# A change to a kernel

A Trainium2 kernel in Tile. Each change is traced through the code before it is run; then its result is given, and at the end why.

## The inputs

From the reference program:

~~~python
D_MODEL = 1024
BATCH = 1
SEQ = 1024
DEPTH = 1
HEAD_DIM = 64
ATTN_Q_HEADS = D_MODEL // (2 * HEAD_DIM)
ATTN_KV_HEADS = ATTN_Q_HEADS // 4
ATTN_GROUP = ATTN_Q_HEADS // ATTN_KV_HEADS
ATTN_WIDTH = ATTN_Q_HEADS * HEAD_DIM
KV_WIDTH = ATTN_KV_HEADS * HEAD_DIM
WINDOW = 128
BLOCK = 128
ROPE_THETA = 500000.0
ROT_DIM = HEAD_DIM // 4
RWKV_HEADS = D_MODEL // (2 * HEAD_DIM)
RWKV_WIDTH = RWKV_HEADS * HEAD_DIM
DECAY_RANK = 64
ICLR_RANK = 64
GATE_RANK = 128
N_BRANCH = 2
D_FF = 4 * D_MODEL
PLE_DIM = 256
NORM_EPS = 1e-6
GN_EPS = 64e-5
O_Q = 0
O_K = O_Q + ATTN_WIDTH
O_V = O_K + KV_WIDTH
O_RWKV = O_V + KV_WIDTH
RWKV_COLS = 3 * RWKV_WIDTH + DECAY_RANK + ICLR_RANK + GATE_RANK
O_GATE = O_RWKV + RWKV_COLS
IN_COLS = O_GATE + N_BRANCH * D_MODEL
kernel_name = 'hybrid_swa_rwkv7_encoder'
_drawn_inputs = setup_inputs
def setup_inputs(seed: int = 0) -> dict:
    key = jax.random.key(seed)
    ks = jax.random.split(key, 32)
    f32 = jnp.float32
    L = DEPTH
    def nrm(k, shape, scale):
        return jax.random.normal(k, shape, f32) * scale
    def gain(k, shape):
        return 1.0 + 0.05 * jax.random.normal(k, shape, f32)
    return {
        'x': nrm(ks[0], (BATCH, SEQ, D_MODEL), 1.0),
        'p': nrm(ks[1], (DEPTH, BATCH, SEQ, PLE_DIM), 1.0),
        'norm_mix': gain(ks[2], (L, D_MODEL)),
        'w_in': nrm(ks[3], (L, D_MODEL, IN_COLS), D_MODEL ** -0.5),
        'shift_mu': jax.random.uniform(ks[4], (L, RWKV_COLS), f32),
        'q_norm': gain(ks[5], (L, HEAD_DIM)),
        'k_norm': gain(ks[6], (L, HEAD_DIM)),
        'sink': nrm(ks[7], (L, ATTN_Q_HEADS), 0.5),
        'w0': jax.random.uniform(ks[8], (L, 2, RWKV_WIDTH), f32, minval=-6.0, maxval=1.0),
        'w2': nrm(ks[9], (L, 2, DECAY_RANK, RWKV_WIDTH), 0.1),
        'a0': nrm(ks[10], (L, 2, RWKV_WIDTH), 0.5),
        'a2': nrm(ks[11], (L, 2, ICLR_RANK, RWKV_WIDTH), ICLR_RANK ** -0.5),
        'g2': nrm(ks[12], (L, GATE_RANK, RWKV_WIDTH), GATE_RANK ** -0.5),
        'k_k': 0.85 + 0.05 * jax.random.normal(ks[13], (L, RWKV_WIDTH), f32),
        'k_a': gain(ks[14], (L, RWKV_WIDTH)),
        'r_k': nrm(ks[15], (L, 2, RWKV_HEADS, HEAD_DIM), 0.1),
        'lnx_w': gain(ks[16], (L, RWKV_WIDTH)),
        'lnx_b': nrm(ks[17], (L, RWKV_WIDTH), 0.02),
        'w_up_attn': nrm(ks[18], (L, ATTN_WIDTH, D_MODEL), ATTN_WIDTH ** -0.5),
        'w_up_rwkv': nrm(ks[19], (L, RWKV_WIDTH, D_MODEL), RWKV_WIDTH ** -0.5),
        'w_out': nrm(ks[20], (L, D_MODEL, D_MODEL), D_MODEL ** -0.5),
        'norm_ffn': gain(ks[21], (L, D_MODEL)),
        'w_ff1': nrm(ks[22], (L, D_MODEL, D_FF), D_MODEL ** -0.5),
        'w_ff2': nrm(ks[23], (L, D_FF, D_MODEL), D_FF ** -0.5),
        'norm_ple': gain(ks[24], (L, D_MODEL)),
        'w_ple_gate': nrm(ks[25], (L, D_MODEL, D_MODEL), D_MODEL ** -0.5),
        'w_ple': nrm(ks[26], (L, PLE_DIM, D_MODEL), PLE_DIM ** -0.5),
    }
def setup_inputs(seed=0):
    import zlib
    import numpy as np
    out = dict(_drawn_inputs(seed))
    spreads = {}
    factors = {'q_norm': 8.0,
     'k_norm': 8.0,
     'sink': 8.0,
     'w2': 4.656,
     'k_k': 3.871,
     'k_a': 3.558,
     'lnx_w': 3.877,
     'lnx_b': 8.0,
     'norm_ple': 26.988}
    for name, (base, spread) in spreads.items():
        noise = np.random.default_rng([zlib.crc32(name.encode()), seed]).standard_normal(out[name].shape)
        drawn = base * np.exp(spread * noise) if base else spread * noise
        out[name] = __import__('jax').numpy.asarray(drawn.astype(out[name].dtype))
    for name, factor in factors.items():
        out[name] = (out[name] * factor).astype(out[name].dtype)
    return out
~~~

## The kernel

This version passes the check below. Parts that the changes do not touch are left out, as marked.

~~~python
from contextlib import ExitStack
import numpy as np
import concourse.bass as bass
import concourse.tile as tile
from concourse import mybir
from concourse._compat import with_exitstack
F32 = mybir.dt.float32
F32R = mybir.dt.float32r
AF = mybir.ActivationFunctionType
ALU = mybir.AluOpType
AX = mybir.AxisListType
PSUM = bass.MemoryType.PSUM
DRAM = bass.MemoryType.DRAM
P = 128
T = 1024
DM = 1024
NT = T // P
KT = DM // P
C = 64
NCH = T // C
NP = 4
NH = 8
ND = 2
FF = 4096
PLE = 256
O_RWKV = 768
O_GATE = 2560
EPS = 1e-6
LOW = 1000000
X1AT = 5
FILL = (96, 6, 6, 8, 10, 10, 10)
GN_EPS = 64e-5
W_SCALE = -0.5 * float(np.exp(np.float64(-0.5)))
PC = {}
# ... lines 35 to 38 left out
NPC = _n
def shape_constants():
    i = np.arange(P)
    one = np.zeros((P, P), np.float32)
    one[(i[:, None] // 64) == (i[None, :] // 64)] = 1.0
    gm = np.zeros((P, ND, P), np.float32)
    s = i[:, None] % 64
    t = i[None, :] % 64
    strict = i[None, :] < 64
    gm[:, 0] = np.where(strict, s < t, s <= t)
    gm[:, 1] = np.where(strict, s > t, s >= t)
    band = np.zeros((P, 3, P), np.float32)
    band[:, 0] = np.where(i[None, :] >= i[:, None], 0.0, -1e30)
    band[:, 2] = np.where(i[None, :] <= i[:, None], 0.0, -1e30)
    inv = np.power(np.float32(500000.0), -np.arange(8, dtype=np.float32) * np.float32(2.0) / np.float32(16))
    ang = np.arange(T, dtype=np.float32)[:, None] * inv[None, :].astype(np.float32)
    cs = np.stack([np.cos(ang), np.sin(ang)], 1).astype(np.float32)
    cs = cs.reshape(NT, P, 2, 8).transpose(1, 0, 2, 3)
    scan = np.ones((P, NCH, C), np.float32)
    scan[:, :, 0] = 0.0
    c = {
        "ident": np.eye(P, dtype=np.float32),
        "one": one,
        "gmask": gm,
# ... lines 63 to 67 left out
def lay_out(inputs):
# ... lines 69 to 81 left out
    out["qkn"] = np.ascontiguousarray(np.concatenate([np.tile(a["q_norm"], 8), np.tile(a["k_norm"], 2), a["sink"]])[None])
# ... lines 83 to 89 left out
def block_kernel(ctx: ExitStack, tc: tile.TileContext, I: dict, out: bass.AP, dbg=None):
    nc = tc.nc
    dbg = dbg or {}
    def dump(name, src):
        if name in dbg:
            nc.sync.dma_start(dbg[name], src)
    def pool(stack, name, bufs=1, **kw):
        return stack.enter_context(tc.tile_pool(name=name, bufs=bufs, reuse_waits="tile", **kw))
    G = pool(ctx, "glob")
    DR = pool(ctx, "dram", space=DRAM)
    def const(name, shape):
        t_ = G.tile(shape, F32, name=name)
        nc.sync.dma_start(t_, I[name])
        return t_
    ra_d = DR.tile([ND, NCH, P, NP, P], F32, name="ra_d")
    bk_d = DR.tile([ND, NCH, P, NP, P], F32, name="bk_d")
    v_d = DR.tile([T, NH * 64], F32, name="v_d")
    sg_d = DR.tile([P, T], F32, name="sg_d")
    bv_d = DR.tile([NP, P, T], F32, name="bv_d")
    at_d = DR.tile([P, NP, T], F32, name="at_d")
    g_d = DR.tile([2 * KT, P, T], F32, name="g_d")
    mg_d = DR.tile([KT, P, T], F32, name="mg_d")
    kT_d = DR.tile([P, 2, 2, T], F32R, name="kT_d")
    qT_d = DR.tile([NT, P, NH, P], F32R, name="qT_d")
    va_d = DR.tile([T, P], F32, name="va_d")
    neghalf = G.tile([P, 1], F32, name="neghalf")
    nc.vector.memset(neghalf, -0.5)
    def rstd_of(pl, ss, n, width, eps):
        ms = pl.tile([P, width], F32, name="ms", tag="rs_ms")
        nc.vector.tensor_scalar(out=ms, in0=ss, scalar1=1.0 / n, scalar2=eps, op0=ALU.mult, op1=ALU.add)
        r = pl.tile([P, width], F32, name="rstd", tag="rs_r")
        nc.gpsimd.tensor_tensor(out=r, in0=ms, in1=neghalf.broadcast_to([P, width]), op=ALU.pow)
        return r
    def split(hi, lo, src, lo_eng=None):
        nc.scalar.copy(hi, src)
        (lo_eng or nc.vector).tensor_tensor(out=lo, in0=src, in1=hi.bitcast(F32), op=ALU.subtract)
    def load_w(pl, tag, src, n, bufs=2, sbufs=2, lo_eng=None, stag=None, parts=1):
        k = src.shape[1]
        hi = pl.tile([P, k, n], F32R, name="whi", tag=tag + "_hi", bufs=bufs)
        lo = pl.tile([P, k, n], F32R, name="wlo", tag=tag + "_lo", bufs=bufs)
        step = k // parts
        for i in range(0, k, step):
            st = pl.tile([P, step, n], F32, name="wst", tag=stag or tag + "_st", bufs=sbufs)
            nc.sync.dma_start(st, src[:, i:i + step])
            split(hi[:, i:i + step], lo[:, i:i + step], st, lo_eng or nc.gpsimd)
        return hi, lo
    def mm3_steps(ps, pairs):
        n = len(pairs)
        for i, (ah, al, bh, bl) in enumerate(pairs):
            nc.tensor.matmul(ps, ah, bh, start=(i == 0), stop=False)
            yield
            nc.tensor.matmul(ps, ah, bl, start=False, stop=False)
            yield
            nc.tensor.matmul(ps, al, bh, start=False, stop=(i == n - 1))
            if i < n - 1:
                yield
    def mm3(ps, pairs):
        n = len(pairs)
        for i, (ah, al, bh, bl) in enumerate(pairs):
            nc.tensor.matmul(ps, ah, bh, start=(i == 0), stop=False)
            nc.tensor.matmul(ps, ah, bl, start=False, stop=False)
            nc.tensor.matmul(ps, al, bh, start=False, stop=(i == n - 1))
    def norm_tile(pl, xt, gain, t):
        xs = pl.tile([P, DM], F32, name="xs", tag="nt_xs")
        ss = pl.tile([P, 1], F32, name="ss", tag="nt_ss")
        nc.scalar.activation(out=xs, in_=xt, func=AF.Square, accum_out=ss)
        r = rstd_of(pl, ss, DM, 1, EPS)
        nc.vector.scalar_tensor_tensor(out=xs, in0=xt, scalar=r, in1=gain, op0=ALU.mult, op1=ALU.mult)
        return xs
    def transpose_steps(pp, tag, xs, hi_of, lo_of, nk=KT):
        for q in range(0, nk, 4):
            w = min(4, nk - q)
            tp = pp.tile([P, 4, P], F32, name="tp", tag=tag, bufs=2)
            for j in range(w):
                nc.tensor.transpose(tp[:, j, :], xs[:, (q + j) * P:(q + j + 1) * P], ident)
            split(hi_of(q, w), lo_of(q, w), tp[:, 0:w, :])
            yield
    def transpose_split(*a, **kw):
        for _ in transpose_steps(*a, **kw):
            pass
    sY, sH1, sH0, sW, sQ, sMM = (ExitStack() for _ in range(6))
    PY = pool(sY, "y", side="right")
    PH1 = pool(sH1, "hT1", side="right")
    PH0 = pool(sH0, "hT0")
    Hh, Hl = [None, None], [None, None]
    for i, ph in ((1, PH1), (0, PH0)):
        Hh[i] = ph.tile([P, KT, 512], F32R, name=f"hh{i}")
        Hl[i] = ph.tile([P, KT, 512], F32R, name=f"hl{i}")
    w_in = I["w_in"].rearrange("(k p) n -> p k n", p=P)
    def proj(c0):
        hi, lo = load_w(PW, "w", w_in[:, :, c0:c0 + P], P, parts=2)
        res = []
        for h in range(2):
            ps = PMM.tile([P, 512], F32, name="mm", tag="mm", bufs=3)
            mm3(ps, [(hi[:, k, :], lo[:, k, :], Hh[h][:, k, :], Hl[h][:, k, :]) for k in range(KT)])
            res.append(ps)
        return res
    def gates(h, pp, **kw):
        for m in range(2 * KT):
            c0 = O_GATE + m * P
            hi, lo = load_w(PWG, "gw", w_in[:, :, c0:c0 + P], P, sbufs=3, parts=2)
            ps = pp.tile([P, 512], F32, name="gmm", **kw)
            yield from mm3_steps(ps, [(hi[:, k, :], lo[:, k, :], Hh[h][:, k, :], Hl[h][:, k, :]) for k in range(KT)])
            th = PWG.tile([P, 512], F32, name="gth", bufs=2)
            nc.scalar.activation(out=th, in_=ps, func=AF.Tanh, scale=0.5)
            nc.sync.dma_start(g_d[m, :, 512 * h:512 * h + 512], th)
            yield
    QW = pool(sQ, "wqkv")
    PMM = pool(sMM, "psA", space=PSUM)
    with ExitStack() as s0:
        A0 = pool(s0, "x0", bufs=2)
        PT0 = pool(s0, "ps0", space=PSUM)
        xts, wq = [], []
        def load_x(t, eng):
            xt = A0.tile([P, DM], F32, name="xt", tag="xt", bufs=4)
            eng.dma_start(xt, I["x"][t * P:(t + 1) * P, :])
            xts.append(xt)
        def load_wq(k, eng):
            st = QW.tile([P, 768], F32, name="wqs", bufs=3)
            eng.dma_start(st, w_in[:, k, 0:768])
            hi = QW.tile([P, 768], F32R, name=f"wqh{k}")
            lo = QW.tile([P, 768], F32R, name=f"wql{k}")
            split(hi, lo, st, nc.vector)
            wq.append((hi, lo))
        load_x(0, nc.sync)
        ident = const("ident", [P, P])
        gain = A0.tile([P, DM], F32, name="gain", bufs=1)
        nc.scalar.dma_start(gain, I["gains"][0:1, :].partition_broadcast(P))
        def normed(t):
            xs = norm_tile(A0, xts[t], gain, t)
            h, tq = divmod(t, 4)
            tsl = slice(tq * P, (tq + 1) * P)
            return transpose_steps(
                PT0, "tp0", xs,
                lambda q, w: Hh[h][:, q:q + w, tsl],
                lambda q, w: Hl[h][:, q:q + w, tsl],
            )
        for _ in normed(0):
            pass
        for k in range(KT):
            load_wq(k, nc.sync)
            if k == X1AT:
                load_x(1, nc.sync)
        cs = QW.tile([P, NT, 2, 8], F32, name="cs")
        nc.sync.dma_start(cs, I["cs"])
        qkn = QW.tile([P, 648], F32, name="qkn")
        nc.sync.dma_start(qkn, I["qkn"].partition_broadcast(P))
        for t in range(2, NT):
            load_x(t, nc.sync)
        gqk = qkn[:, 0:640].rearrange("p (h d) -> p h d", d=64)
        NQK = NH + 2
        parts = []
        def heads(t):
            q2, k4 = parts[t]
            qkT = QW.tile([P, NH + 4, P], F32R, name="qkT", bufs=1)
            for q in range(3):
                tp = PT0.tile([P, 4, P], F32, name="qtp", tag="tp0", bufs=2)
                for j in range(4):
                    src = q2[:, 4 * q + j, :, :] if q < 2 else k4[:, j // 2, j % 2, :, :]
                    nc.tensor.transpose(tp[:, j, :], src.bitcast(F32), ident)
                nc.scalar.copy(qkT[:, 4 * q:4 * q + 4, :], tp)
                yield
            nc.gpsimd.dma_start(qT_d[t], qkT[:, 0:NH, :])
            nc.gpsimd.dma_start(kT_d[:, :, :, t * P:(t + 1) * P], qkT[:, NH:NH + 4, :].rearrange("p (a b) t -> p a b t", a=2))
        for t in range(NT):
            tps = normed(t + 1) if t + 1 < NT else iter(())
            hps = heads(t - 2) if t > 1 else iter(())
            order = {0: tps, 1: hps, 3: tps, 4: hps, 6: hps}
            h, tq = divmod(t, 4)
            tsl = slice(tq * P, (tq + 1) * P)
            qkv = QW.tile([P, 768], F32, name="qkv", bufs=2)
            pss = [PT0.tile([P, 384], F32, name="psq", bufs=3) for _ in range(2)]
            for k in range(KT):
                ah, al = Hh[h][:, k, tsl], Hl[h][:, k, tsl]
                for g in range(2):
                    gs = slice(384 * g, 384 * g + 384)
                    nc.tensor.matmul(pss[g], ah, wq[k][0][:, gs], start=(k == 0), stop=False)
                    nc.tensor.matmul(pss[g], ah, wq[k][1][:, gs], start=False, stop=False)
                    nc.tensor.matmul(pss[g], al, wq[k][0][:, gs], start=False, stop=(k == KT - 1))
                next(order.get(k, iter(())), None)
            for it in (tps, hps):
                for _ in it:
                    pass
            for g in range(2):
                nc.scalar.copy(qkv[:, 384 * g:384 * g + 384], pss[g])
            nc.sync.dma_start(va_d[t * P:(t + 1) * P, :], qkv[:, 640:768])
            qk = qkv[:, 0:640].rearrange("p (h d) -> p h d", d=64)
            qn = QW.tile([P, NQK, 64], F32, name="qn", bufs=1)
            nc.scalar.activation(out=qn, in_=qk, func=AF.Square)
            ss = QW.tile([P, NQK], F32, name="ss2", bufs=1)
            nc.vector.tensor_reduce(out=ss, in_=qn, axis=AX.X, op=ALU.add)
            nc.vector.tensor_scalar(out=ss, in0=ss, scalar1=1.0 / 64, scalar2=EPS, op0=ALU.mult, op1=ALU.add)
            r = QW.tile([P, NQK], F32, name="r2", bufs=1)
            nc.gpsimd.tensor_tensor(out=r, in0=ss, in1=neghalf.broadcast_to([P, NQK]), op=ALU.pow)
            qn = QW.tile([P, NQK, 64], F32, name="qn", bufs=1)
# ... lines 285 to 289 left out
            u = [QW.tile([P, NQK, 8], F32, name=f"u{i}", bufs=1) for i in range(4)]
# ... lines 291 to 296 left out
            q2 = QW.tile([P, NH, 2, 64], F32R, name="q2", bufs=3)
            nc.scalar.copy(q2[:, :, 0, :], qn[:, 0:NH])
            nc.vector.tensor_tensor(out=q2[:, :, 1, :], in0=qn[:, 0:NH], in1=q2[:, :, 0, :].bitcast(F32), op=ALU.subtract)
            k4 = QW.tile([P, 2, 2, 2, 64], F32R, name="k4", bufs=3)
            kt = qn[:, NH:NH + 2]
            for j in range(2):
                nc.scalar.copy(k4[:, :, 0, j, :], kt)
                nc.vector.tensor_tensor(out=k4[:, :, 1, j, :], in0=kt, in1=k4[:, :, 0, 0, :].bitcast(F32), op=ALU.subtract)
            parts.append((q2, k4))
        for t in (NT - 2, NT - 1):
            for _ in heads(t):
                pass
    sQ.close()
    PW = pool(sW, "wA", side="right")
    kT = PY.tile([P, 2, 2, T], F32R, name="kT", tag="yk")
    nc.gpsimd.dma_start(kT, kT_d)
    one = const("one", [P, P])
    gmask = const("gmask", [P, ND, P])
    pc = G.tile([P, NPC], F32, name="pc")
    nc.sync.dma_start(pc, I["pc"])
    one64 = G.tile([P, P], F32, name="one64")
    nc.vector.tensor_scalar_mul(one64, one, 1.0 / 64)
    Dt = G.tile([P, ND, NP, NCH], F32, name="Dt")
    def col(name, j):
        return pc[:, PC[name] + j:PC[name] + j + 1]
    with ExitStack() as s1:
        A1 = pool(s1, "prep")
        PX = pool(s1, "psx", space=PSUM)
        omm = A1.tile([P, 14], F32, name="omm")
        hmu = A1.tile([P, 14], F32, name="hmu")
# ... lines 327 to 329 left out
        hb = A1.tile([P, 16], F32, name="hb")
        w00 = PC["w0"]
        nc.vector.tensor_scalar_mul(hb, pc[:, w00:w00 + 16], 0.5)
        hka = A1.tile([P, 4], F32, name="hka")
        oka = A1.tile([P, 4], F32, name="oka")
        nc.vector.tensor_scalar_mul(hka, pc[:, PC["k_a"]:PC["k_a"] + 4], 0.5)
        nc.vector.tensor_scalar(out=oka, in0=hka, scalar1=-1.0, scalar2=1.0, op0=ALU.mult, op1=ALU.add)
        wa2 = A1.tile([P, ND, 512], F32, name="wa2")
        nc.sync.dma_start(wa2, I["wa2"])
        scan = A1.tile([P, T], F32, name="scan")
        nc.sync.dma_start(scan, I["scan"])
        def shifted(c0, mi):
            pss = proj(c0)
            zr = A1.tile([P, T + 2], F32, name="zr", bufs=2)
            nc.vector.memset(zr[:, 0:1], 0.0)
            nc.vector.memset(zr[:, T + 1:T + 2], 0.0)
            zc = z = A1.tile([P, T], F32, name="z", bufs=4)
            for h in range(2):
                nc.scalar.copy(zr[:, 1 + 512 * h:513 + 512 * h], pss[h])
                nc.scalar.activation(out=zc[:, 512 * h:512 * h + 512], in_=pss[h], func=AF.Copy, scale=omm[:, mi:mi + 1])
            sm = A1.tile([P, T], F32, name="sm", bufs=1)
            nc.gpsimd.tensor_tensor(out=sm, in0=zr[:, 0:T], in1=zr[:, 2:T + 2], op=ALU.add)
            nc.vector.scalar_tensor_tensor(out=z, in0=sm, scalar=hmu[:, mi:mi + 1], in1=zc, op0=ALU.mult, op1=ALU.add)
            return z
        wl = A1.tile([P, T], F32, name="wl")
        z = shifted(O_RWKV + 1536, 12)
        dump("z12", z)
        nc.scalar.activation(out=wl[0:64, :], in_=z[0:64, :], func=AF.Tanh)
        nc.scalar.copy(wl[64:128, :], z[64:128, :])
        z = shifted(O_RWKV + 1664, 13)
        sg = A1.tile([P, T], F32, name="sg", tag="th", bufs=2)
        nc.scalar.activation(out=sg, in_=z, func=AF.Tanh, scale=0.5)
# ... lines 362 to 364 left out
        def lora(d, p, rows, bias_col):
            th = A1.tile([P, T], F32, name="th", bufs=2)
            for h in range(2):
                ps = PX.tile([P, 512], F32, name="px", tag="px", bufs=3)
                nc.tensor.matmul(ps, wa2[rows, d, p * P:(p + 1) * P], wl[rows, 512 * h:512 * h + 512], start=True, stop=True)
                nc.scalar.activation(out=th[:, 512 * h:512 * h + 512], in_=ps, func=AF.Tanh, scale=0.5, bias=hb[:, bias_col:bias_col + 1])
            return th
        def add_bonus(p, rk, vz):
            bv = A1.tile([P, T], F32, name="bv", tag="vt", bufs=1)
            for h in range(2):
                hs = slice(512 * h, 512 * h + 512)
                ps = PX.tile([P, 512], F32, name="px", tag="px", bufs=3)
                nc.tensor.matmul(ps, one, rk[:, hs], start=True, stop=True)
                nc.vector.tensor_tensor(out=bv[:, hs], in0=ps, in1=vz[:, hs], op=ALU.mult)
            nc.sync.dma_start(bv_d[p], bv)
        bonus = None
        for p in range(NP):
            kz = shifted(O_RWKV + 512 + p * P, 4 + p)
            rz = shifted(O_RWKV + p * P, p)
            if bonus:
                add_bonus(*bonus)
            vz = shifted(O_RWKV + 1024 + p * P, 8 + p)
            kk = A1.tile([P, T], F32, name="kk", bufs=1)
            ri = A1.tile([P, T], F32, name="ri", tag="sm", bufs=1)
            sq = A1.tile([P, T], F32, name="sq", tag="th", bufs=2)
            nc.scalar.activation(out=sq, in_=kz, func=AF.Square, scale=col("k_k", p))
            for h in range(2):
                hs = slice(512 * h, 512 * h + 512)
                ps = PX.tile([P, 512], F32, name="px", tag="px", bufs=3)
# ... lines 394 to 400 left out
            for d in range(ND):
                th = lora(d, p, slice(0, 64), d * NP + p)
                nc.vector.tensor_scalar(out=th, in0=th, scalar1=W_SCALE, scalar2=W_SCALE, op0=ALU.mult, op1=ALU.add)
                sl = slice(None) if d == 0 else slice(None, None, -1)
                nc.vector.tensor_tensor_scan(out=th[:, sl], data0=scan, data1=th[:, sl], initial=0.0, op0=ALU.mult, op1=ALU.add)
                Lc = th.rearrange("p (c t) -> p c t", t=C)
                E = A1.tile([P, NCH, C + 1], F32, name="E", bufs=1)
                Ei = A1.tile([P, NCH, C], F32, name="Ei", bufs=1)
# ... lines 409 to 415 left out
                nc.scalar.activation(out=Ei, in_=Lc, func=AF.Exp, scale=-1.0)
                sl = slice(None) if d == 0 else slice(None, None, -1)
                nc.vector.tensor_copy(Dt[:, d, p, sl], E2[:, :, last])
                ra = A1.tile([P, NCH, 2, C], F32, name="ra", bufs=1)
                bk = A1.tile([P, NCH, 2, C], F32, name="bk", bufs=1)
                def ch(x):
                    return x.rearrange("p (c t) -> p c t", t=C)
# ... lines 423 to 425 left out
                kd = A1.tile([P, T], F32, name="kd", bufs=1)
# ... lines 427 to 432 left out
                if d == 0:
                    rk = A1.tile([P, T], F32, name="rk", bufs=1)
# ... lines 435 to 437 left out
                    nc.gpsimd.tensor_tensor(out=rk, in0=rk, in1=rz, op=ALU.mult)
                nc.sync.dma_start(ra_d[d, :, :, p, :].rearrange("c q x -> q c x"), ra.rearrange("q c a t -> q c (a t)"))
                nc.sync.dma_start(bk_d[d, :, :, p, :].rearrange("c q x -> q c x"), bk.rearrange("q c a t -> q c (a t)"))
                if d == 0:
                    vt = A1.tile([P, NT, P], F32, name="vt", bufs=1)
                    for q in range(2):
                        tp = PX.tile([P, 4, P], F32, name="vtp", tag="vtp", bufs=2)
                        for j in range(4):
                            nc.tensor.transpose(tp[:, j, :], vz[:, (4 * q + j) * P:(4 * q + j + 1) * P], ident)
                        nc.scalar.copy(vt[:, 4 * q:4 * q + 4, :], tp)
                    nc.sync.dma_start(v_d[:, p * P:(p + 1) * P].rearrange("(t q) c -> q t c", q=P), vt)
            bonus = (p, rk, vz)
        add_bonus(*bonus)
    sW.close()
    sMM.close()
    sFL = ExitStack()
    PFL = pool(sFL, "psfill", space=PSUM)
    sPG = ExitStack()
    PWG = pool(sPG, "wG", side="right")
    with ExitStack() as s2:
        A2 = pool(s2, "att")
        PA = pool(s2, "psatt", space=PSUM)
        band = A2.tile([P, 3, P], F32, name="band")
        nc.sync.dma_start(band, I["band"])
        V = A2.tile([P, NT, P], F32, name="V")
# ... lines 463 to 465 left out
        sink = A3.tile([P, NH], F32, name="sink")
        nc.sync.dma_start(sink, I["qkn"][:, 640:648].partition_broadcast(P))
        nsink = A3.tile([P, NH], F32, name="nsink")
        nc.vector.tensor_scalar_mul(nsink, sink, -1.0)
        for n in range(NT):
            qT = A3.tile([P, NH, P], F32R, name="qT", bufs=2)
            nc.gpsimd.dma_start(qT, qT_d[n])
            k0, k1 = max(n - 1, 0), min(n + 2, NT)
            nk = k1 - k0
            b0 = k0 - (n - 1)
            pTs = []
            for kv in range(2):
                hs = slice(4 * kv, 4 * kv + 4)
                mx = A3.tile([P, 4], F32, name="mx", bufs=2)
                nm = A3.tile([P, 4], F32, name="nm", bufs=2)
                sums = A3.tile([P, 4], F32, name="sums", bufs=2)
                es = A3.tile([P, 4], F32, name="es", bufs=2)
                sm = A3.tile([P, 4, 3 * P], F32, name="smk", bufs=2)
                for h in range(4):
                    sc = PA.tile([P, nk * P], F32, name="sc", tag="sc", bufs=2)
                    for j in range(2):
                        nc.tensor.matmul(sc, qT[:, 4 * kv + h, :], kT[:, kv, j, k0 * P:k1 * P], start=(j == 0), stop=(j == 1))
                    nc.vector.tensor_tensor_reduce(
                        out=sm[:, h, 0:nk * P], in0=sc, in1=band[:, b0:b0 + nk, :].rearrange("p b t -> p (b t)"), scale=1.0,
                        scalar=-3.0e38, op0=ALU.add, op1=ALU.max, accum_out=mx[:, h:h + 1])
                nc.vector.scalar_tensor_tensor(out=nm, in0=mx, scalar=-0.125, in1=nsink[:, hs], op0=ALU.mult, op1=ALU.min)
                nc.vector.tensor_tensor(out=es, in0=sink[:, hs], in1=nm, op=ALU.add)
                nc.scalar.activation(out=es, in_=es, func=AF.Exp)
                for h in range(4):
                    nc.scalar.activation(out=sm[:, h, 0:nk * P], in_=sm[:, h, 0:nk * P], func=AF.Exp, scale=0.125, bias=nm[:, h:h + 1],
                                         accum_out=sums[:, h:h + 1])
                nc.vector.tensor_tensor(out=es, in0=es, in1=sums, op=ALU.add)
                nc.vector.reciprocal(es, es)
                pT = A3.tile([P, 3, 4, P], F32, name="pT", bufs=3)
                pTs.append(pT)
                for h in range(4):
                    nc.vector.tensor_scalar_mul(sm[:, h, 0:nk * P], sm[:, h, 0:nk * P], es[:, h:h + 1])
                    pt = PA.tile([P, 3, P], F32, name="pt", tag="tp", bufs=3)
                    for j in range(nk):
                        nc.tensor.transpose(pt[:, j, :], sm[:, h, j * P:(j + 1) * P], ident)
                    if h % 2 == 0:
                        nc.vector.tensor_copy(pT[:, 0:nk, h, :], pt[:, 0:nk, :])
                    else:
                        nc.scalar.copy(pT[:, 0:nk, h, :], pt[:, 0:nk, :])
            po = PA.tile([P, 4, P], F32, name="po", tag="po", bufs=1)
            for j in range(nk):
                for kv in range(2):
                    nc.tensor.matmul(po[kv * 64:kv * 64 + 64], V[:, k0 + j, kv * 64:kv * 64 + 64], pTs[kv][:, j, :, :], start=(j == 0), stop=(j == nk - 1))
            at = A3.tile([P, 4, P], F32, name="at", bufs=1)
            nc.scalar.copy(at, po)
            nc.sync.dma_start(at_d[:, :, n * P:(n + 1) * P], at)
            if n == 0:
# ... lines 518 to 520 left out
        with tc.high_priority(offset=-LOW):
            for _ in gates(0, PFL, tag="fill", bufs=2):
                pass
    sH0.close()
    y = PY.tile([P, NP, T], F32, name="y", tag="yk")
    sB, sPB = ExitStack(), ExitStack()
    PB = pool(sPB, "psB", space=PSUM)
    sR, sE, sU = ExitStack(), ExitStack(), ExitStack()
    epi = {}
    wua = I["w_up_attn"].rearrange("(a k p) n -> a p k n", a=2, p=64)
    def beside():
        yield from gates(1, PFL, tag="fill", bufs=2)
        sPG.close()
        sH1.close()
        epi["RWA"] = pool(sR, "rwA", side="right")
        epi["E"] = pool(sE, "epi", side="right")
        UA = pool(sU, "ua", side="right")
        for h in range(2):
            hs = slice(512 * h, 512 * h + 512)
            aTh = UA.tile([P, NP, 512], F32R, name="aTh", bufs=1)
            aTl = UA.tile([P, NP, 512], F32R, name="aTl", bufs=1)
            for k in range(NP):
                at = UA.tile([P, 512], F32, name="atl", bufs=2)
                nc.sync.dma_start(at, at_d[:, k, hs])
                split(aTh[:, k, :], aTl[:, k, :], at)
            for m in range(KT):
                st = UA.tile([P, NP, P], F32, name="wust", bufs=1)
                for a in range(2):
                    nc.sync.dma_start(st[a * 64:a * 64 + 64], wua[a][:, :, m * P:(m + 1) * P])
                hi = UA.tile([P, NP, P], F32R, name="wuhi", bufs=2)
                lo = UA.tile([P, NP, P], F32R, name="wulo", bufs=2)
                split(hi, lo, st, nc.gpsimd)
                g = UA.tile([P, 512], F32, name="gta", bufs=1)
                nc.sync.dma_start(g, g_d[m, :, hs])
                ps = PFL.tile([P, 512], F32, name="uaps", tag="fill", bufs=2)
# ... lines 556 to 558 left out
                yield
        sU.close()
    filler = beside()
    def fill(n=1 << 30):
        for _ in range(n):
            if next(filler, 0) == 0:
                break
    def tset(ap, e):
        v = ap.rearrange("q (a t) -> q a t", a=4)
        return v[:, 1:3, :] if e == 0 else v[:, 0::3, :]
    rw = [None, None]
    def epilogue(e):
        E_ = epi["E"]
        rp = epi["RWA"] if e == 0 else epi["RWB"]
        rwh = rp.tile([P, NP, 512], F32R, name=f"rwh{e}")
        rwl = rp.tile([P, NP, 512], F32R, name=f"rwl{e}")
        rw[e] = (rwh, rwl)
        if e == 0:
            epi["g2"] = E_.tile([P, 512], F32, name="g2")
            nc.sync.dma_start(epi["g2"], I["g2"])
            epi["eps"] = E_.tile([P, 1], F32, name="gne")
            nc.vector.memset(epi["eps"], GN_EPS)
        sge = E_.tile([P, 2, 256], F32, name="sge", bufs=1)
        nc.sync.dma_start(sge, tset(sg_d, e))
        for p in range(NP):
            bv = E_.tile([P, 2, 256], F32, name="bve", bufs=1)
            nc.sync.dma_start(bv, tset(bv_d[p], e))
            yv = tset(y[:, p, :], e)
            ps = PB.tile([P, 2, 256], F32, name="mups", tag="gps", bufs=2)
            nc.tensor.matmul(ps, one64, yv, start=True, stop=True)
            yd = E_.tile([P, 2, 256], F32, name="yd", bufs=1)
            nc.vector.tensor_tensor(out=yd, in0=yv, in1=ps, op=ALU.subtract)
            sq = E_.tile([P, 2, 256], F32, name="ysq", bufs=1)
            nc.scalar.activation(out=sq, in_=yd, func=AF.Square)
            ps = PB.tile([P, 2, 256], F32, name="vaps", tag="gps", bufs=2)
# ... lines 594 to 599 left out
            ps = PB.tile([P, 2, 256], F32, name="gps2", tag="gps", bufs=2)
# ... lines 601 to 606 left out
    NB = 4
    BG1 = pool(sB, "gm1")
    BG0 = pool(sB, "gm0")
    BI = pool(sB, "inv")
    BP = pool(sB, "prod")
    sBC = ExitStack()
    B = pool(sBC, "chunks")
    gm = [[bg.tile([P, NB, NH, P], F32, name=f"gm{i}{d}") for d in range(ND)] for i, bg in ((0, BG0), (1, BG1))]
    Sb = [[B.tile([P, ND, 2, 2, 64], F32, name=f"Sb{g}{i}") for i in range(2)] for g in range(2)]
    for t_ in Sb[0] + Sb[1]:
        nc.gpsimd.memset(t_, 0.0)
    Sc = [None, None]
    own = [slice(0, 64), slice(64, 128)]
    oth = [slice(64, 128), slice(0, 64)]
    def products(s, d):
        b, ci = divmod(s, NB)
        c = s if d == 0 else NCH - 1 - s
        r_ = BP.tile([P, NP, P], F32, name="rap", bufs=2)
        nc.sync.dma_start(r_, ra_d[d, c])
        b_ = BP.tile([P, NP, P], F32, name="bkp", bufs=2)
        nc.sync.dma_start(b_, bk_d[d, c])
        for q in range(2):
            rows = slice(q * 64, q * 64 + 64)
            ps = PB.tile([P, NP, P], F32, name="gps", tag="gps", bufs=2)
# ... lines 631 to 636 left out
    def inverse(b):
        gp = [gm[b % 2][d].rearrange("s c h t -> s (c h) t") for d in range(ND)]
        Lp = BI.tile([P, 32, 32], F32, name="Lp", tag="inv", bufs=3)
# ... lines 640 to 645 left out
        Z = BI.tile([P, 32, 32], F32, name="Z", tag="inv", bufs=3)
        nc.gpsimd.memset(Z, 0.0)
        nc.gpsimd.memset(Z.rearrange("p r c -> p (r c)")[:, ::33], 1.0)
        tmp = BI.tile([P, 256], F32, name="tmp")
# ... lines 650 to 656 left out
        Zn = BI.tile([P, 32, 32], F32, name="Zn", tag="inv", bufs=3)
        Zt = BI.tile([P, 32, 32], F32, name="Zt", tag="inv", bufs=3)
        nc.vector.transpose(out=Zn.rearrange("r p c -> r c p"), in_=Z.rearrange("p r c -> p c r"))
        nc.vector.transpose(out=Zt.rearrange("c p r -> c r p"), in_=Z)
        for d in range(ND):
            src = Zt if d == 0 else Zn
            for k in range(2):
                rows = slice(d * 64 + k * 32, d * 64 + k * 32 + 32)
                nc.scalar.copy(gp[d][rows, :, k * 32:k * 32 + 32], src[rows])
        zs[b] = (Zn, Zt)
    def inverse_off(b):
# ... lines 668 to 671 left out
        Q = BI.tile([P, 32, 32], F32, name="Q", tag="inv", bufs=3)
        for hp in range(2):
            qs = PB.tile([P, 16, 32], F32, name="qps", tag="gps", bufs=2)
            for j in range(16):
                i = 16 * hp + j
                mm = nc.tensor.matmul(qs[f_q, j, :], gp[0][f_l, i, 32:64], Zn[f_l, i, :], start=True, stop=True)
                if i == 0:
                    tc.keep_in_program_order(mm)
                nc.tensor.matmul(qs[b_q, j, :], gp[1][b_l, i, 0:32], Zt[b_l, i, :], start=True, stop=True)
            nc.scalar.copy(Q[f_q, 16 * hp:16 * hp + 16, :], qs[f_q])
            nc.scalar.copy(Q[b_q, 16 * hp:16 * hp + 16, :], qs[b_q])
        for hp in range(2):
            qs = PB.tile([P, 16, 32], F32, name="qps", tag="gps", bufs=2)
            for j in range(16):
                i = 16 * hp + j
                nc.tensor.matmul(qs[f_l, j, :], Q[f_q, i, :], Zt[f_q, i, :], start=True, stop=True)
                nc.tensor.matmul(qs[b_l, j, :], Q[b_q, i, :], Zn[b_q, i, :], start=True, stop=True)
            nc.scalar.copy(gp[0][f_l, 16 * hp:16 * hp + 16, 32:64], qs[f_l])
            nc.scalar.copy(gp[1][b_l, 16 * hp:16 * hp + 16, 0:32], qs[b_l])
    ch_ra, ch_tm, ch_uv = {}, {}, {}
    def operands(s):
        cd = (s, NCH - 1 - s)
        for d in range(ND):
            r_ = B.tile([P, NP, P], F32, name="rac", bufs=4)
            nc.sync.dma_start(r_, ra_d[d, cd[d]])
            b_ = B.tile([P, NP, P], F32, name="bkc", bufs=2)
            nc.sync.dma_start(b_, bk_d[d, cd[d]])
            tp = PB.tile([P, NP, P], F32, name="tmps", tag="gps", bufs=2)
            for q in range(NP):
                nc.tensor.transpose(tp[:, q, :], b_[:, q, :], ident)
            t_ = B.tile([P, NH, 64], F32, name="tm", bufs=4)
            nc.scalar.copy(t_, tp.rearrange("p q (h j) -> p (q h) j", h=2))
            ch_ra[s, d], ch_tm[s, d] = r_, t_
        for g in range(2):
            UV = B.tile([P, ND, 4, 64], F32, name=f"UV{g}", bufs=2)
            for d in range(ND):
                nc.sync.dma_start(UV[oth[d], d], v_d[cd[d] * C:(cd[d] + 1) * C, 256 * g:256 * g + 256].rearrange("t (h i) -> t h i", i=64))
                nc.gpsimd.memset(UV[own[d], d], 0.0)
            ch_uv[s, g] = UV
    def w_part(s, g):
        ci, gs, h0, UV = s % NB, gm[(s // NB) % 2], 4 * g, ch_uv[s, g]
        wp = PB.tile([P, 4, 64], F32, name="wps", tag="ch", bufs=3)
# ... lines 714 to 724 left out
        Wt = B.tile([P, 4, 64], F32, name=f"Wt{g}", bufs=1)
        nc.vector.tensor_copy(Wt, wp)
        return Wt
    def u_part(s, g, Wt):
        ci, gs, h0, UV = s % NB, gm[(s // NB) % 2], 4 * g, ch_uv[s, g]
        up = PB.tile([P, 4, 64], F32, name="ups", tag="ch", bufs=3)
        for d in range(ND):
            for h in range(4):
                nc.tensor.matmul(up[own[d], h, :], gs[d][own[d], ci, h0 + h, 0:64], Wt[own[d], h, :], start=True, stop=True)
        nc.vector.tensor_copy(UV[own[0], 0], up[own[0]])
        nc.scalar.copy(UV[own[1], 1], up[own[1]])
    def s_part(s, g):
        h0, UV = 4 * g, ch_uv[s, g]
        sp = PB.tile([P, ND, 2, 64], F32, name="sps", tag="ch", bufs=3)
# ... lines 739 to 745 left out
        if s > 0:
            Tc = B.tile([P, ND, 2, 64], F32, name=f"Tc{g}", bufs=1)
# ... lines 748 to 751 left out
        Sc[g] = B.tile([P, ND, 2, 64], F32, name=f"Sc{g}", bufs=2)
        (nc.gpsimd if s > 0 else nc.vector).tensor_tensor(out=Sc[g], in0=Tc, in1=dec, op=ALU.mult)
    def y_part(s, g):
        ci, gs, h0, UV = s % NB, gm[(s // NB) % 2], 4 * g, ch_uv[s, g]
        cd = (s, NCH - 1 - s)
        yp = PB.tile([P, ND, 2, C], F32, name="yps", tag="yp", bufs=1)
# ... lines 758 to 764 left out
        for d in range(ND):
            yo = y[:, 2 * g:2 * g + 2, cd[d] * C:(cd[d] + 1) * C]
            if s < NCH // 2:
                nc.scalar.copy(yo, yp[:, d])
            else:
                nc.vector.tensor_tensor(out=yo, in0=yo, in1=yp[:, d], op=ALU.add)
# ... lines 771 to 777 left out
    inverse_off(0)
    ep = None
    for s in range(NCH):
        b, ci = divmod(s, NB)
        todo = [(t, d) for t in ahead.get(s, ()) for d in range(ND)]
        def between(k):
            for _ in range(min(2 if len(todo) > 2 else 1, len(todo))):
                products(*todo.pop(0))
            fill(FILL[k + (0 if s < NCH // 2 else 3)])
# ... lines 787 to 804 left out
        if s > 11:
            next(ep)
    sBC.close()
    for _ in ep:
        pass
    ep = epilogue(1)
    for p in range(NP):
        if p == 0:
            fill()
            PW2 = pool(sE, "wC", side="right")
            epi["RWB"] = pool(sE, "rwB", side="right")
        next(ep)
    for _ in ep:
        pass
    dump("y", y)
    sB.close()
    sX, sM, sO = ExitStack(), ExitStack(), ExitStack()
    AC = pool(sM, "act")
    WO1 = pool(sO, "wo1")
    wov = I["w_out"].rearrange("(k p) n -> p k n", p=P)
    wo = {}
    wur = I["w_up_rwkv"].rearrange("(k p) n -> p k n", p=P)
    mTh, mTl = [None, None], [None, None]
    for e in (1, 0):
        mTh[e] = AC.tile([P, KT, 512], F32R, name=f"mh{e}", tag=f"a{e}", bufs=1)
        mTl[e] = AC.tile([P, KT, 512], F32R, name=f"ml{e}", tag=f"b{e}", bufs=1)
    for e in range(2):
        for m in range(KT):
            hi, lo = load_w(PW2, "wu", wur[:, :, m * P:(m + 1) * P], P, bufs=2, sbufs=2)
            g = PW2.tile([P, 2, 256], F32, name="g1t", bufs=2)
            nc.sync.dma_start(g, tset(g_d[KT + m], e))
            mg = PW2.tile([P, 2, 256], F32, name="mgt", bufs=2)
            nc.sync.dma_start(mg, tset(mg_d[m], e))
            ps = PFL.tile([P, 2, 256], F32, name="mmc", tag="fill", bufs=2)
# ... lines 839 to 842 left out
        if e == 0:
            wo[0] = load_w(WO1, "wo0", wov[:, :, 0:256], 256, bufs=1, sbufs=1, stag="wo_st")
    sPB.close()
    sFL.close()
    sE.close()
    sR.close()
    sY.close()
    XP = pool(sX, "x1", side="right")
    x1 = [XP.tile([P, DM], F32, name=f"x1_{t}") for t in range(NT)]
    torder = [2, 3, 4, 5, 0, 1, 6, 7]
    with ExitStack() as s7:
        WO2 = pool(s7, "wo2", side="right")
        PO = pool(s7, "psO", space=PSUM)
        for n in (1, 2, 3):
            wo[n] = load_w(WO2, f"wo{n}", wov[:, :, 256 * n:256 * n + 256], 256, bufs=1, sbufs=1, stag="wo_st",
                           lo_eng=nc.vector if n == 1 else None)
        def out_proj(i, ns):
            t = torder[i]
            e, tq = divmod(i, 4)
            tsl = slice(tq * P, (tq + 1) * P)
            for n in ns:
                nsl = slice(256 * n, 256 * n + 256)
                hi, lo = wo[n]
                ps = PO.tile([P, 256], F32, name="mmo", tag="mm", bufs=3)
                mm3(ps, [(mTh[e][:, k, tsl], mTl[e][:, k, tsl], hi[:, k, :], lo[:, k, :]) for k in range(KT)])
                nc.vector.scalar_tensor_tensor(out=x1[t][:, nsl], in0=ps, scalar=0.5, in1=x1[t][:, nsl], op0=ALU.mult, op1=ALU.add)
        for i in range(NT):
            t = torder[i]
            nc.sync.dma_start(x1[t], I["x"][t * P:(t + 1) * P, :])
            out_proj(i, (0,))
        sO.close()
        F1 = pool(sM, "ff1")
        gainf = F1.tile([P, DM], F32, name="gainf")
# ... lines 876 to 878 left out
        def load_w1(f):
            w1[f] = load_w(F1, "w1", w1v[:, :, f * P:(f + 1) * P], P, bufs=2, sbufs=1)
        load_w1(0)
        Fh, Fl = [None, None], [None, None]
        for i in range(NT):
            out_proj(i, (1, 2, 3))
            e, tq = divmod(i, 4)
            if tq == 3:
                Fh[e] = AC.tile([P, KT, 512], F32R, name=f"fh{e}", tag=f"a{e}", bufs=1)
                Fl[e] = AC.tile([P, KT, 512], F32R, name=f"fl{e}", tag=f"b{e}", bufs=1)
                for u in range(4):
                    t = torder[4 * e + u]
                    xs = norm_tile(F1, x1[t], gainf, t)
                    transpose_split(
                        PO, "tpf", xs,
                        lambda q, w: Fh[e][:, q:q + w, u * P:(u + 1) * P],
                        lambda q, w: Fl[e][:, q:q + w, u * P:(u + 1) * P],
                    )
        load_w1(1)
    if "x1" in dbg:
        for t in range(NT):
            nc.sync.dma_start(dbg["x1"][t * P:(t + 1) * P, :], x1[t])
    sF = ExitStack()
    F2 = pool(sF, "ff2", side="right")
    sPS = ExitStack()
    PF = pool(sPS, "psF", space=PSUM)
    GF = 2
    NG = FF // P // GF
    sP = ExitStack()
    hid, w2t = {}, {}
    def ff1(g):
        for f in range(g * GF, g * GF + GF):
# ... lines 911 to 914 left out
            hh = F2.tile([P, T], F32R, name="hidh", bufs=4)
            hl = F2.tile([P, T], F32R, name="hidl", bufs=4)
            for e in range(2):
                es = slice(512 * e, 512 * e + 512)
                ps = PF.tile([P, 512], F32, name="ff1ps", tag="ff1", bufs=3)
                mm3(ps, [(hi[:, k, :], lo[:, k, :], Fh[e][:, k, :], Fl[e][:, k, :]) for k in range(KT)])
                r = F2.tile([P, 512], F32, name="relu", bufs=2)
                nc.scalar.activation(out=r, in_=ps, func=AF.Relu)
                sq = F2.tile([P, 512], F32, name="rsq", bufs=1)
# ... lines 924 to 926 left out
    def ff2(g):
        fs = range(g * GF, g * GF + GF)
        for i in range(NT):
            t = torder[i]
            tsl = slice(i * P, (i + 1) * P)
            for n in range(2):
                nsl = slice(512 * n, 512 * n + 512)
                ps = PF.tile([P, 512], F32, name="ff2ps", tag="ff2", bufs=3)
                mm3(ps, [(hid[f][0][:, tsl], hid[f][1][:, tsl], w2t[f][0][:, 0, nsl], w2t[f][1][:, 0, nsl]) for f in fs])
                nc.vector.tensor_tensor(out=x1[t][:, nsl], in0=x1[t][:, nsl], in1=ps, op=ALU.add)
# ... lines 937 to 940 left out
    ff1(NG - 1)
    sM.close()
    PLEW = pool(sP, "plew")
    gainp = PLEW.tile([P, DM], F32, name="gainp")
# ... lines 945 to 954 left out
    for t in torder:
        xs = norm_tile(E2, x1[t], gainp, t)
        hph = E2.tile([P, KT, P], F32R, name="hph", bufs=2)
        hpl = E2.tile([P, KT, P], F32R, name="hpl", bufs=2)
        transpose_split(PF, "tpf", xs, lambda q, w: hph[:, q:q + w, :], lambda q, w: hpl[:, q:q + w, :])
        pt = E2.tile([P, PLE], F32, name="pt", bufs=2)
        nc.sync.dma_start(pt, I["p"][t * P:(t + 1) * P, :])
        pph = E2.tile([P, 2, P], F32R, name="pph", bufs=2)
        ppl = E2.tile([P, 2, P], F32R, name="ppl", bufs=2)
        transpose_split(PF, "tpf", pt, lambda q, w: pph[:, q:q + w, :], lambda q, w: ppl[:, q:q + w, :], nk=2)
        o = E2.tile([P, DM], F32, name="o", bufs=2)
        for n in range(2):
            nsl = slice(512 * n, 512 * n + 512)
            pw = PF.tile([P, 512], F32, name="pwps", tag="ff2", bufs=3)
            mm3(pw, [(pph[:, k, :], ppl[:, k, :], wph[:, k, nsl], wpl[:, k, nsl]) for k in range(2)])
            th = E2.tile([P, 512], F32, name="pth", bufs=2)
            for m in range(2):
                gh, gl = wg[2 * n + m]
                ps = PF.tile([P, 256], F32, name="plps", tag="ff1", bufs=3)
# ... lines 974 to 982 left out
_INS = [
# ... lines 984 to 986 left out
def kernel(**inputs):
# ... lines 988 to 992 left out
    for name in _INS:
        a = laid[name]
        arrays[f"in_{name}_dram"] = a
        I[name] = nc.dram_tensor(f"in_{name}_dram", a.shape, mybir.dt.from_np(a.dtype), kind="ExternalInput").ap()
    o = nc.dram_tensor("out_0_dram", (T, DM), F32, kind="ExternalOutput").ap()
# ... lines 998 to 1002 left out
~~~

## The check

Each version is built for the chip and then run in the instruction-level simulator with its race detector on. The run must end, and the outputs must be finite and agree with the reference within bounds. A version can fail by a data race, a semaphore race, a deadlock, NaN or inf, wrong values, a read of memory that it has not written, or a refusal by the build. The simulator fills memory that was never written with NaN and refuses most reads of bytes that still belong to an earlier tile. Tile gives a tile its slot at its first write; tiles of one tag take their slots in the order in which the code first writes them, while other ready work may be reordered; a deadlock over slots is found when the kernel is built.

## Change 1, to the kernel above

~~~diff
--- before.py
+++ after.py
@@ -156,10 +156,10 @@
         r = rstd_of(pl, ss, DM, 1, EPS)
         nc.vector.scalar_tensor_tensor(out=xs, in0=xt, scalar=r, in1=gain, op0=ALU.mult, op1=ALU.mult)
         return xs
-    def transpose_steps(pp, tag, xs, hi_of, lo_of, nk=KT):
+    def transpose_steps(pp, tag, xs, hi_of, lo_of, nk=KT, bufs=2):
         for q in range(0, nk, 4):
             w = min(4, nk - q)
-            tp = pp.tile([P, 4, P], F32, name="tp", tag=tag, bufs=2)
+            tp = pp.tile([P, 4, P], F32, name="tp", tag=tag, bufs=bufs)
             for j in range(w):
                 nc.tensor.transpose(tp[:, j, :], xs[:, (q + j) * P:(q + j + 1) * P], ident)
             split(hi_of(q, w), lo_of(q, w), tp[:, 0:w, :])
@@ -167,7 +167,7 @@
     def transpose_split(*a, **kw):
         for _ in transpose_steps(*a, **kw):
             pass
-    sY, sH1, sH0, sW, sQ, sMM = (ExitStack() for _ in range(6))
+    sY, sH1, sH0, sW, sQ, sMM, sA = (ExitStack() for _ in range(7))
     PY = pool(sY, "y", side="right")
     PH1 = pool(sH1, "hT1", side="right")
     PH0 = pool(sH0, "hT0")
@@ -197,7 +197,7 @@
     QW = pool(sQ, "wqkv")
     PMM = pool(sMM, "psA", space=PSUM)
     with ExitStack() as s0:
-        A0 = pool(s0, "x0", bufs=2)
+        A0 = pool(sA, "x0", bufs=2)
         PT0 = pool(s0, "ps0", space=PSUM)
         xts, wq = [], []
         def load_x(t, eng):
@@ -220,9 +220,10 @@
             h, tq = divmod(t, 4)
             tsl = slice(tq * P, (tq + 1) * P)
             return transpose_steps(
-                PT0, "tp0", xs,
+                PMM, "mm", xs,
                 lambda q, w: Hh[h][:, q:q + w, tsl],
                 lambda q, w: Hl[h][:, q:q + w, tsl],
+                bufs=3,
             )
         for _ in normed(0):
             pass
@@ -255,6 +256,11 @@
             tps = normed(t + 1) if t + 1 < NT else iter(())
             hps = heads(t - 2) if t > 1 else iter(())
             order = {0: tps, 1: hps, 3: tps, 4: hps, 6: hps}
+            if t == NT - 1:
+                sA.close()
+                PW = pool(sW, "wA", side="right")
+                hp6 = heads(NT - 2)
+                order = {0: hps, 1: hps, 2: hps, 5: hp6, 6: hp6, 7: hp6}
             h, tq = divmod(t, 4)
             tsl = slice(tq * P, (tq + 1) * P)
             qkv = QW.tile([P, 768], F32, name="qkv", bufs=2)
@@ -267,7 +273,7 @@
                     nc.tensor.matmul(pss[g], ah, wq[k][1][:, gs], start=False, stop=False)
                     nc.tensor.matmul(pss[g], al, wq[k][0][:, gs], start=False, stop=(k == KT - 1))
                 next(order.get(k, iter(())), None)
-            for it in (tps, hps):
+            for it in set(order.values()):
                 for _ in it:
                     pass
             for g in range(2):
@@ -303,11 +309,10 @@
                 nc.scalar.copy(k4[:, :, 0, j, :], kt)
                 nc.vector.tensor_tensor(out=k4[:, :, 1, j, :], in0=kt, in1=k4[:, :, 0, 0, :].bitcast(F32), op=ALU.subtract)
             parts.append((q2, k4))
-        for t in (NT - 2, NT - 1):
-            for _ in heads(t):
-                pass
+        z12 = proj(O_RWKV + 1536)
+        for _ in heads(NT - 1):
+            pass
     sQ.close()
-    PW = pool(sW, "wA", side="right")
     kT = PY.tile([P, 2, 2, T], F32R, name="kT", tag="yk")
     nc.gpsimd.dma_start(kT, kT_d)
     one = const("one", [P, P])
@@ -338,8 +343,8 @@
         nc.sync.dma_start(wa2, I["wa2"])
         scan = A1.tile([P, T], F32, name="scan")
         nc.sync.dma_start(scan, I["scan"])
-        def shifted(c0, mi):
-            pss = proj(c0)
+        def shifted(c0, mi, pss=None):
+            pss = pss or proj(c0)
             zr = A1.tile([P, T + 2], F32, name="zr", bufs=2)
             nc.vector.memset(zr[:, 0:1], 0.0)
             nc.vector.memset(zr[:, T + 1:T + 2], 0.0)
@@ -352,7 +357,7 @@
             nc.vector.scalar_tensor_tensor(out=z, in0=sm, scalar=hmu[:, mi:mi + 1], in1=zc, op0=ALU.mult, op1=ALU.add)
             return z
         wl = A1.tile([P, T], F32, name="wl")
-        z = shifted(O_RWKV + 1536, 12)
+        z = shifted(O_RWKV + 1536, 12, z12)
         dump("z12", z)
         nc.scalar.activation(out=wl[0:64, :], in_=z[0:64, :], func=AF.Tanh)
         nc.scalar.copy(wl[64:128, :], z[64:128, :])
@@ -370,6 +375,13 @@
                 nc.scalar.activation(out=th[:, 512 * h:512 * h + 512], in_=ps, func=AF.Tanh, scale=0.5, bias=hb[:, bias_col:bias_col + 1])
             return th
         def add_bonus(p, rk, vz):
+            vt = A1.tile([P, NT, P], F32, name="vt", bufs=1)
+            for q in range(2):
+                tp = PX.tile([P, 4, P], F32, name="vtp", tag="vtp", bufs=2)
+                for j in range(4):
+                    nc.tensor.transpose(tp[:, j, :], vz[:, (4 * q + j) * P:(4 * q + j + 1) * P], ident)
+                nc.scalar.copy(vt[:, 4 * q:4 * q + 4, :], tp)
+            nc.sync.dma_start(v_d[:, p * P:(p + 1) * P].rearrange("(t q) c -> q t c", q=P), vt)
             bv = A1.tile([P, T], F32, name="bv", tag="vt", bufs=1)
             for h in range(2):
                 hs = slice(512 * h, 512 * h + 512)
@@ -438,14 +450,6 @@
                     nc.gpsimd.tensor_tensor(out=rk, in0=rk, in1=rz, op=ALU.mult)
                 nc.sync.dma_start(ra_d[d, :, :, p, :].rearrange("c q x -> q c x"), ra.rearrange("q c a t -> q c (a t)"))
                 nc.sync.dma_start(bk_d[d, :, :, p, :].rearrange("c q x -> q c x"), bk.rearrange("q c a t -> q c (a t)"))
-                if d == 0:
-                    vt = A1.tile([P, NT, P], F32, name="vt", bufs=1)
-                    for q in range(2):
-                        tp = PX.tile([P, 4, P], F32, name="vtp", tag="vtp", bufs=2)
-                        for j in range(4):
-                            nc.tensor.transpose(tp[:, j, :], vz[:, (4 * q + j) * P:(4 * q + j + 1) * P], ident)
-                        nc.scalar.copy(vt[:, 4 * q:4 * q + 4, :], tp)
-                    nc.sync.dma_start(v_d[:, p * P:(p + 1) * P].rearrange("(t q) c -> q t c", q=P), vt)
             bonus = (p, rk, vz)
         add_bonus(*bonus)
     sW.close()
~~~

### Trace

1. Hunks in order.
- `transpose_steps`: gains `bufs`, default 2.
- New stack `sA`; pool `x0` (`A0`, left side) is entered on `sA` instead of `s0`.
- `normed`: transposes go to `PMM`, tag `mm`, `bufs=3`, shape [128,4,128] fp32.
- At `t == 7`: `sA.close()`, `PW` (right side) opens, `hp6 = heads(6)`, new `order`.
- Drain loop runs over `set(order.values())`.
- Tail: `z12 = proj(O_RWKV + 1536)`, then `heads(7)`; the later `PW` line goes.
- `shifted` takes an optional `pss`; the first call receives `z12`.
- The `vt` block moves from the `d == 0` branch into `add_bonus`, ahead of `bv` (tag `vt`).

2. PSUM banks in the first phase. `PMM` tag `mm` has 3 slots of 2 KiB. `PT0` has `tp0` with 2 slots and `psq` with 3 slots of 1536 bytes, each padded to a bank. The total is 3+2+3 = 8 banks. `PMM` was already open around `PT0`. The new `tp` is 4×128×4 = 2048 bytes, the same as `mm` [128,512], and asks for the same `bufs=3` as `proj`. No bank is added. `split` reads `tp` from ScalarE and VectorE, each with one PSUM input.

3. Pool nesting. The left side opens `PH0`, `QW`, `A0`. `A0` closes at t=7, before `sQ.close()`, so it is last in, first out. The right side opens `PY`, `PH1`, `PW`, and `sW.close()` precedes `sH1.close()`. Is `A0` used after `sA.close()`? `normed(t + 1)` runs `norm_tile` at once, and the last call is `normed(7)` at t=6, drained in that trip. At t=7 `tps = iter(())`. All `load_x` calls are traced before the loop. `proj` reads `PW` as a closure variable, assigned at t=7 before the call after the loop.

4. SBUF at the new moment, per partition, in bytes.
- `Hh`/`Hl`: 4×16384 = 65536. `PY` tag `yk`: 16384.
- `QW`: `wqs` 9216, `wqh/wql` 49152, `cs` 512, `qkn` 2592, `qkT` 6144, `qkv` 6144, `qn` 2560, `q2` 12288, `k4` 6144, `u`, `ss2`, `r2` about 1500. That is about 96300.
- `A0`: `xt` 16384, `gain` 4096, `nt_xs` 8192, small tiles. That is about 28800.
- `PW`: `w_hi` and `w_lo` 2×2×4096, `w_st` 2×2048, total 20480.

The passing code held about 207000 bytes plus `G` with `A0` open. With `PW` in place of `A0` it holds about 198700 plus `G`, roughly 8 KiB less. Whether the builder counts the pools as overlapping is not printed. The close precedes the open in the trace.

5. The heads generators. Before t=7 the trips run `heads(0)` to `heads(4)`, at t=2..6. At t=7, `hps = heads(5)` and `hp6 = heads(6)`, and `parts[6]` was appended at t=6. Steps k=0,1,2 advance `hps` through q=0,1,2, each ending at `yield` after the copy. The two `dma_start` lines from `qkT` come after the third `yield`, so they are not yet traced. At k=5, `hp6` starts and allocates a second `qkT` of the same tag, `bufs=1`. Its copies are traced at k=5,6,7. The DMAs of `heads(5)` are traced only in the drain loop, after those copies.

6. Does that close a cycle over the single `qkT` slot? Name the tiles qkT5 and qkT6.
- qkT6's first write, `nc.scalar.copy(qkT[:, 0:4, :], tp)` at k=5, needs the slot.
- The slot frees when both gpsimd DMAs reading qkT5 have finished.
- Those DMAs depend only on the three qkT5 copies of k=0..2 and on the DRAM tiles `qT_d` and `kT_d`. Those copies depend on transposes of `q2` and `k4` from t=5.

None of these needs qkT6. Tile may reorder ready work, and the tag's first writes stay in code order, qkT5 then qkT6. The DMAs can therefore go ahead of the blocked copy. The two tiles are separate objects, so neither read sees the other's data.

7. Could GpSimd hold the qkT5 DMAs behind something that waits on qkT6? GpSimd work traced between k=0 and the drain at t=7 is nil, since `normed` is not called. The drain order of the `set` is not fixed. If `hp6` drains first, the qkT6 DMAs are traced before the qkT5 DMAs on the same queue. In strict trace order that would be a cycle: qkT6 DMA, qkT6 copy, slot, qkT5 DMA behind the qkT6 DMA. But the qkT6 DMA is not ready while its copies wait, and the qkT5 DMAs are ready. With reordering of ready work the qkT5 DMAs go first. Both write `qT_d` (indices 5 and 6) and `kT_d` (columns 640:768 and 768:896). If Tile ordered these writes per whole tile rather than per region, the reversed trace order would form a cycle. The Trainium skill does not say which granularity applies. The regions are disjoint, so a cycle is possible but not shown.

8. `tp0` slots at t=7. The `hp6` transposes for q=0 and q=1 take both slots, and q=2 waits for the first qkT6 copy. Later PE work includes the k=7 matmuls, traced before that step, and t=7's own `psq` tiles, which do not need `tp0`. The wait ends once step 6 resolves. `q2` and `k4` have `bufs=3`: tile 7 reuses tile 4's slot, which `heads(4)` released at t=6.

9. Drain for t<7. The set holds `tps` and `hps`. `tps` has two steps, consumed at k=0 and k=3, so draining it emits nothing. Draining `hps` emits its DMAs as before.

10. `z12` lifetime. `proj` takes two `mm` slots out of three, after the last `normed` tile. Column 768+1536 is the same as before. All of `Hh`/`Hl` is written by `normed(0..7)`. The reads are the ScalarE copies in `shifted`, while `PMM` stays open until `sMM.close()`. `heads(7)` uses only `tp0`. The next `proj` gets the third slot and then waits for `shifted` to read `z12`, which is traced earlier. `PX` opens after `PT0` closes: 3+3+2 = 8 banks. A non-empty list makes `pss or proj(c0)` skip the second projection.

11. The `vt` move. In `add_bonus(p)` the order on tag `vt` is `vt`, DMA to `v_d`, then `bv`, then the next `vt`. Each release depends only on its own DMA. Is `vz` still live? Tag `z` has 4 slots. The sequence is vz(p), kz(p+1), rz(p+1), `add_bonus(p)`, vz(p+1). vz(p)'s slot is not wanted until kz(p+2), and `bv` already read it at this point. The final `add_bonus(*bonus)` covers p=3, so all 512 columns of `v_d` are written before `operands` reads them.

12. Weighing. Banks, SBUF space, pool order, `z12` and `vt` close on printed lines. The riskiest new access is qkT6's first write while qkT5's readers are traced later, on one slot. It closes because `nc.gpsimd.dma_start(qT_d[t], qkT[:, 0:NH, :])` for t=5 depends only on earlier copies and can be moved ahead. A build-time deadlock remains possible through the unfixed `set` order, but it is not certain. The forecast is a pass.

Verdict before the run: it passes the check (chance of passing: 62 in 100).

### Result

The version passed the check.

## Why change 1 passed

A near version produced NaN or inf:

~~~text
NonfiniteError: kT_d_68 has 65536 nan elements, 12.5%
~~~

From that version to this one:

~~~diff
--- before.py
+++ after.py
@@ -274,5 +274,5 @@
                     nc.tensor.matmul(pss[g], al, wq[k][0][:, gs], start=False, stop=(k == KT - 1))
                 next(order.get(k, iter(())), None)
-            for it in (tps, hps):
+            for it in set(order.values()):
                 for _ in it:
                     pass
~~~

The rule comes from the code: `heads` is a generator whose stores, `nc.gpsimd.dma_start(qT_d[t], ...)` and `nc.gpsimd.dma_start(kT_d[:, :, :, t * P:(t + 1) * P], ...)`, stand after its third `yield`. Three `next` calls trace only transposes and copies; a fourth advance traces the stores.

The change removes `heads(NT - 2)` from the tail loop, which ran it to the end, and creates `hp6` at t=7. `order` advances `hp6` three times, at k=5, 6 and 7. The line that finishes it is `for it in set(order.values()):`, whose set holds `hps` and `hp6` at t=7. For t<7 it holds `tps` and `hps`, as before.

The near version kept `for it in (tps, hps):`, which does not name `hp6`, so both stores of `heads(6)` were never traced. Columns 768:896 of `kT_d` stayed unwritten: 128×2×2×128 = 65536 of 524288 elements, 12.5%, the figures in the message. The simulator fills unwritten memory with NaN. The read is likely `nc.gpsimd.dma_start(kT, kT_d)`; the message names only the tensor. `qT_d[6]` is also unwritten there, which the message does not report. In the original kernel `for t in (NT - 2, NT - 1):` exhausted `heads(6)`. On a chip that version would load stale DRAM as keys (not run).

The trace in hindsight. Step 5 held the deciding fact, stores after the third `yield`, and step 7 drained `hp6` through the set. The trace never stated that this drain alone traces the stores of `heads(6)`; steps 7 and 12 treated the set only as a deadlock risk. Steps 6 and 7 rested on Tile moving the ready qkT5 DMAs ahead, and step 7 left the granularity of DRAM dependencies open. Step 4 left pool overlap open. The pass settles space and the `qkT` slot for this build. Which set order it drew is not printed, so the other order may be not run.

To carry over. When a generator of instructions is moved from a loop that exhausts it into a schedule of `next` calls, count the calls against its `yield`s and find the line that traces the code after the last `yield`. Stores placed there are dropped unless a further advance, here the drain loop's, reaches the new generator.
